# A change to a kernel

A Trainium2 kernel in raw Bass. Each change is traced through the code before it is run; then its result is given, and at the end why.

## The inputs

From the reference program:

~~~python
D_MODEL = 2048
BATCH = 1
SEQ = 256
DEPTH = 1
D_MIX = D_MODEL
D_FOURIER = D_MIX // 2
N_FOURIER_GROUPS = 4
FOURIER_GROUP = D_FOURIER // N_FOURIER_GROUPS
D_MLSTM = D_MIX - D_FOURIER
N_MLSTM_HEADS = 4
HEAD_V = D_MLSTM // N_MLSTM_HEADS
HEAD_QK = HEAD_V // 2
D_QK = N_MLSTM_HEADS * HEAD_QK
N_GATES = 4 * N_MLSTM_HEADS
D_IN = D_FOURIER + 2 * D_QK + 2 * D_MLSTM + N_GATES
CHUNK = 64
D_FF = 5632
CONV_W = 3
N_MOD = 6
EPS = 1e-6
M_INIT = -1e30
SSM_WIDTH = 1024
SSM_GROUP = 16
SSM_GROUPS = SSM_WIDTH // SSM_GROUP
SSM_STATE = 64
DT_MIN = 1e-3
DT_MAX = 1e-1
N_HEADS = 16
N_KV = 4
HEADS_PER_KV = N_HEADS // N_KV
HEAD_DIM = 64
CMP_LEN = 32
CMP_STRIDE = 16
CMP_HID = 256
SEL_BLOCK = 64
N_SEL = 16
WINDOW = 512
Q_BLOCK = 128
SEL_FORCE = 1e4
NEG_INF = -1e30
N_BUCKETS = 32
MAX_DIST = 1024
Q_COLS = N_HEADS * HEAD_DIM
KV_COLS = N_KV * HEAD_DIM
NSA_GATE_COLS = 3 * N_HEADS
IN_COLS = SSM_WIDTH + Q_COLS + 6 * KV_COLS + NSA_GATE_COLS + 2 * D_MODEL
def setup_inputs(seed=0):
    out = dict(first_inputs(seed))
    for name, value in second_inputs(seed + 1).items():
        if name != "x":
            out[name + "_2"] = value
    return out
def setup_inputs(seed=0):
    import zlib
    import numpy as np
    out = dict(_drawn_inputs(seed))
    spreads = {}
    factors = {'norm1_w': 6.776,
     'mlstm_norm_w': 8.0,
     'norm2_w': 7.417,
     'b_conv': 7.484,
     'ssm_a_re_2': 200.0,
     'cmp_pos_2': 6.415,
     'ffn2_post_g_2': 3.473,
     'ssm_a_im_2': 31.44,
     'ssm_log_dt_2': 33.72,
     'ssm_b_re_2': 43.624,
     'ssm_b_im_2': 43.52,
     'ssm_c_re_2': 43.784,
     'ssm_c_im_2': 43.64}
    for name, (base, spread) in spreads.items():
        noise = np.random.default_rng([zlib.crc32(name.encode()), seed]).standard_normal(out[name].shape)
        drawn = base * np.exp(spread * noise) if base else spread * noise
        out[name] = jnp.asarray(drawn.astype(out[name].dtype))
    for name, factor in factors.items():
        out[name] = (out[name] * factor).astype(out[name].dtype)
    return out
~~~

## The kernel

This version passes the check below. Parts that the changes do not touch are left out, as marked.

~~~python
import math
from contextlib import ExitStack
import numpy as np
import concourse.bass as bass
from concourse import mybir
F32 = mybir.dt.float32
F32R = mybir.dt.float32r
ACT = mybir.ActivationFunctionType
ALU = mybir.AluOpType
AX = mybir.AxisListType
ds = bass.ds
P = 128
T = 256
MT = T // P
D = 2048
# ... lines 16 to 20 left out
EPS = 1e-6
UNIT = 2048
SLOTS = 4
HALF = 1024
# ... lines 25 to 29 left out
NH, NKV, DH = 16, 4, 64
TILE_CHUNK = (*range(22), 24, 25)
V_IN2 = 22 * P
NCMP = 15
NEG = -1e30
# ... lines 35 to 40 left out
    def then(self, ins):
        self.n += 1
        ins.then_inc(self.sem, 1)
        self.eng.wait_ge(self.sem, self.n)
# ... lines 45 to 47 left out
        for part, (_, chunks) in enumerate(PARTS):
# ... lines 49 to 54 left out
    plan, unit, split = {"ada": (0, 0, ADA)}, ADA, 0
    for name, n, n_split in order:
        plan[name] = (unit, split, n)
# ... lines 58 to 83 left out
def build(nc, I, out):
    plan = stream_plan()
# ... lines 86 to 90 left out
    def sb(name, cols, dt=F32, at=None, parts=P):
        at = here[0] if at is None else at
        t = nc.alloc_sbuf_tensor_at(name, [parts, cols], dt, offset=at)
        here[0] = max(here[0], at + (4 * cols + 31) // 32 * 32)
        return t
    stage = sb("stage", SLOTS * UNIT)
    w_hi = sb("w_hi", 2 * UNIT, F32R)
    w_lo = sb("w_lo", 2 * UNIT, F32R)
    XT = here[0]
# ... lines 100 to 102 left out
    x_nat = sb("x_nat", MT * D)
    OV = here[0]
    hid_hi = sb("hid_hi", 24 * T, F32R)
    hid_lo = sb("hid_lo", 24 * T, F32R)
    FN = here[0]
    f_nat = sb("f_nat", MT * D)
    RB = here[0]
    row = sb("row", D)
    ident = sb("ident", P)
    cols = sb("cols", 6 * P)
# ... lines 113 to 118 stand in the diff
    turn = sb("turn", 2 * 512)
    conv_a = sb("conv_a", 2 * T)
# ... lines 121 to 163 left out
    strips = sb("strips", NH * T, at=FN)
# ... lines 165 to 180 left out
    vc_blk = sb("vc_blk", 4 * T, at=OV + 4096)
    here[0] = VC + 4 * T
# ... lines 183 to 193 stand in the diff
    live = sb("live", 1)
# ... lines 195 to 197 left out
    bc = sb("bc", 2 * ST * 16, at=OV + 28672)
    bn = sb("bn", 2 * 512, at=OV + 32768)
# ... lines 200 to 215 left out
    ps = ctx.enter_context(nc.psum_tensor("ps", [P, 8 * 512], F32))
# ... lines 217 to 223 stand in the diff
    late_in = [sem(f"late_in{s}") for s in range(4)]
    hi_made = sem("hi_made")
    split_made = sem("split_made")
    split_used = sem("split_used")
# ... lines 228 to 231 left out
    names = """const_in tab_in tab_ready raw_turned cols_made c_in csilu_made mod_made x_in
        ada_used mod_summed late_acc mod_turned norm_ssq norm_var norm_std norm_xhat norm_rs piece_made norm_turned norm_scaled norm_hi norm_done
        tile_copied rows_taken wg_in wg_split_hi wg_split g_rows g_rows_copied g_made g_copied
        dft_in four1 four1_copied four2 four2_even four2_copied four2_hi mix_lo
        gt_made f_dve f_act ec_made ec_copied
# ... lines 237 to 243 stand in the diff
        s5_in p_act p_dve bn_made bt_made bt_copied cw_made
# ... lines 245 to 247 left out
    S = {n: sem(n) for n in names}
    sg_sent = [sem(f"sg_sent{s}") for s in range(4)]
    N_SMALL, N_S5 = 7, 8
# ... lines 251 to 255 left out
    def bank(b, a=0, n=512, parts=P):
        return ps[0:parts, b * 512 + a:b * 512 + a + n]
    def chunk(t, k, m=None):
        t, at = (t[0], 2 * k * T + t[1]) if isinstance(t, tuple) else (t, k * T)
# ... lines 260 to 266 left out
    def slot(s):
        return stage[:, s * UNIT:(s + 1) * UNIT]
# ... lines 269 to 272 left out
    C_F1, C_MP = 2 * P + 88, 2 * P + 104
# ... lines 274 to 280 stand in the diff
    QUARTER_AT = {1: 0, 2: 1, 4: 2, 6: 3, 8: 4}
    X_SPAN = ((0, HALF), (HALF, 512), (HALF + 512, 512))
    def span(p, m):
        a, n = X_SPAN[p]
        return slice(m * D + a, m * D + a + n)
# ... lines 286 to 289 left out
    def _(sp):
# ... lines 291 to 388 left out
        load("vr", 4, 1, value_rows(I["w_in_2"]))
# ... lines 390 to 396 stand in the diff
                sp.wait_ge(split_made, plan["gg"][1] + (i * 4 + u - SLOTS + 1))
                sp.dma_start(dst, src).then_inc(landed[u], 16)
                if u % 2:
                    h = i * 2 + u // 2
                    sp.dma_start(rev_dram[ds(h, 1)],
                                 rev_rows[ds(h, 1), :].unsqueeze(1).to_broadcast([1, P, 384])).then_inc(S["rev_spread"], 16)
# ... lines 403 to 440 left out
    def _(pool):
        link = Steps(pool, pool_step)
# ... lines 443 to 463 left out
        for dst, src in loads:
# ... lines 465 to 499 left out
        def spread_row(src, at=0):
# ... lines 501 to 540 left out
        for c in range(2):
            for k in range(2):
                pool.dma_start(w2[:, c * P + k * DH:c * P + (k + 1) * DH], I["cmp_k_w2_2"][c * P:(c + 1) * P, :]).then_inc(S["small_in"], 16)
        pool.dma_start(w2[:, 2 * P:3 * P].rearrange("p (c n) -> p c n", n=DH),
                       I["cmp_v_w2_2"].rearrange("(c p) n -> p c n", p=P)).then_inc(S["small_in"], 16)
        for k in range(2):
# ... lines 547 to 559 stand in the diff
                           I[n].rearrange("(j g) p c -> (g p) j c", g=2)).then_inc(S["s5_in"], 16)
        def load_c(half):
# ... lines 562 to 585 left out
        for pr in range(16):
# ... lines 587 to 595 left out
            pool.tensor_tensor(part[0], part[0], part[1], ALU.subtract)
# ... lines 597 to 599 left out
                spread_b((pr + 3) // 2)
            if pr == 5:
# ... lines 602 to 609 stand in the diff
        pool.wait_ge(split_used, plan["gg"][1] + 34)
        for s in range(4):
            pool.wait_ge(sg_sent[s], 16 * 8)
        return_gates(sg_a, 0, 4, 0)
# ... lines 614 to 620 stand in the diff
                       bass.AP(rev_dram.tensor, 127, [[383, P], [P * 384, NH], [1, T]])).then_inc(S["strips_in"], 16)
        pool.wait_ge(S["sg_in"], 32)
        return_gates(sg_a, 8, 8, 8)
        pool.wait_ge(split_used, plan["mix"][1] + 9)
# ... lines 625 to 627 left out
        pool.wait_ge(split_used, plan["mix"][1] + 18)
        pool.dma_start(x_nat[:, :], x_dram).then_inc(S["x_in"], 16)
        pool.wait_ge(split_used, plan["wo"][1] + 10)
# ... lines 631 to 635 left out
        at = m * HALF + n * 512
# ... lines 637 to 670 left out
    def up_phase(eng, split, s2, s3, s1, chunks, split_down, pending=nothing, boundary=None, unroll=False,
                 middle=None, scaled=nothing, s0=nothing):
# ... lines 673 to 692 left out
        last = chunks - 2
# ... lines 694 to 709 left out
        at = s % 2 * 768 + e * 384 + m * P
# ... lines 711 to 724 left out
    def half_done(eng, name, half):
        eng.wait_ge(split_used, plan[name][1] + plan[name][2] // 2 * (half + 1) + 2)
    def head_squares(act, h):
        act.wait_ge(S["num_taken"], 2 * h + 2)
        for m in range(MT):
            if h + m:
                act.wait_ge(S["h_ssq"], 2 * h + m)
            act.activation(turn[:, 0:256], h_nat[:, m * 1024 + h * 256:m * 1024 + (h + 1) * 256], ACT.Square,
                           accum_out=stats[:, 8 + m * 4 + h:9 + m * 4 + h]).then_inc(S["h_ssq"], 1)
    def gate_rows(pe, n, b, wg):
        for k in range(KC):
            wh, wl = (w[:, k * n:(k + 1) * n] for w in wg)
# ... lines 737 to 749 left out
    def _(act):
        link = Steps(act, act_step)
        def split(name, per_body, i, u):
            first, before, _ = plan[name]
            earlier = first // SLOTS
            act.wait_ge(landed[u % SLOTS], (earlier + u // SLOTS + 1 + i * (per_body // SLOTS)) * 16)
            act.wait_ge(split_used, before + u + 1 + i * per_body)
            act.activation(w_hi[:, u % 2 * UNIT:(u % 2 + 1) * UNIT], slot(u % SLOTS), ACT.Copy).then_inc(hi_made, 1)
        def split_out(u):
            at = out_place(u)
            act.wait_ge(landed[at % SLOTS], (at // SLOTS + 1) * 16)
            act.wait_ge(split_used, 32 + u + 1)
            act.activation(w_hi[:, u % 2 * UNIT:(u % 2 + 1) * UNIT], slot(at % SLOTS), ACT.Copy).then_inc(hi_made, 1)
# ... lines 763 to 768 stand in the diff
            first, before, _ = plan["mix"]
            at = mix_place(g)
            act.wait_ge(landed[at % SLOTS], (first // SLOTS + at // SLOTS + 1) * 16)
            act.wait_ge(split_used, before + g + 1)
            act.activation(w_hi[:, g % 2 * UNIT:(g % 2 + 1) * UNIT], slot(at % SLOTS), ACT.Copy).then_inc(hi_made, 1)
        def square(part, col, count):
            if count:
                act.wait_ge(S["norm_ssq"], count)
            n = part.shape[1]
            act.activation(turn[:, 0:n] if n <= HALF else scrap[:, 0:n], part, ACT.Square,
                           accum_out=stats[:, col:col + 1]).then_inc(S["norm_ssq"], 1)
        def root(e, n=2):
            act.wait_ge(S["norm_var"], ROOT_AT[e] + 1)
            act.activation(stats[:, 20:20 + n], stats[:, 16:16 + n], ACT.Sqrt).then_inc(S["norm_std"], 1)
        def keep_gate_table():
            act.activation(stats[:, 31:32], ones_col[:, :], ACT.Silu)
        def keep_root_table():
            act.activation(stats[:, 31:32], ones_col[:, :], ACT.Sqrt)
        def square_pieces(e, src, p, first=0, step=2, place=None):
# ... lines 788 to 798 stand in the diff
        def norm_split(n):
            for g in range(8):
                act.wait_ge(S["norm_scaled"], 8 * n + g + 1)
                act.activation(duo(xt_hi, g), turned_duo(g), ACT.Copy).then_inc(S["norm_hi"], 1)
# ... lines 803 to 851 left out
        def ffn_rows(n, enter, after):
# ... lines 853 to 1014 left out
        def enter_ffn1(split):
# ... lines 1016 to 1023 left out
            scaled_hi(2, 6, C_F1)
            scaled_hi(2, 7, C_F1)
# ... lines 1026 to 1031 stand in the diff
                    square_pieces(e, f_nat, 0)
                    keep_root_table()
            return after
        def post_root(e):
            square_pieces(e, f_nat, 1)
            square_pieces(e, f_nat, 2)
            root(e)
# ... lines 1039 to 1055 left out
        def square_half(h):
            act.wait_ge(S["piece_made"], NEW_AT[6] + 4 * h + 4)
# ... lines 1058 to 1064 stand in the diff
                act.wait_ge(S["s5_in"], 16 * N_S5)
            else:
                act.wait_ge(S["cos_made"], pr)
            for e in range(2):
                last = act.activation(trig[:, e * T:(e + 1) * T], trow[:, :], ACT.Copy,
# ... lines 1070 to 1101 left out
        def values_out():
            act.wait_ge(split_used, plan["vr"][1] + 6)
            for m in range(MT):
                act.activation(pt2[:, 22 * T:28 * T].rearrange("p (x n) -> p x n", n=T)[:, m:m + 5:4],
                               bank(2 + m).rearrange("p (b n) -> p b n", b=2), ACT.Copy).then_inc(S["vn_copied"], 1)
        def send_gate(t):
            act.wait_ge(S["tile_copied"], 32 + t - 4 + 1)
# ... lines 1109 to 1123 stand in the diff
                split_values(t)
            elif 4 <= t < 28:
# ... lines 1126 to 1175 left out
        mix = plan["mix"][1]
# ... lines 1177 to 1212 left out
        for i in range(NH + 2):
            if i < NH:
                act.wait_ge(S["sc_max"], i + 1)
                for e in range(2):
                    for m in range(MT):
                        x = 4 * i + 2 * e + m
                        part = soft_part(i, e, m)
                        last = act.activation(part, part, ACT.Exp, scale=-1.0, bias=sm[:, 64 + x:65 + x],
                                              accum_out=sm[:, 128 + x:129 + x])
# ... lines 1222 to 1260 left out
    def _(dve):
        link = Steps(dve, dve_step)
        dve.sem_inc(S["hid_made"], 2)
        dve.sem_inc(S["pair_d1"], 2)
        dve.sem_inc(S["pair_sum"], 2)
        def split(name, per_body, i, u):
            before = plan[name][1]
            dve.wait_ge(hi_made, before + u + 1 + i * per_body)
            part = slice(u % 2 * UNIT, (u % 2 + 1) * UNIT)
            dve.tensor_tensor(w_lo[:, part], slot(u % SLOTS), w_hi[:, part].bitcast(F32),
                              ALU.subtract).then_inc(split_made, 1)
        def split_out(u):
            dve.wait_ge(hi_made, 32 + u + 1)
            part = slice(u % 2 * UNIT, (u % 2 + 1) * UNIT)
# ... lines 1275 to 1281 stand in the diff
            dve.tensor_tensor(w_lo[:, part], slot(mix_place(g) % SLOTS), w_hi[:, part].bitcast(F32),
                              ALU.subtract).then_inc(split_made, 1)
        def rest(dst, src, hi, signal):
            dve.tensor_tensor(dst, src, hi.bitcast(F32), ALU.subtract).then_inc(signal, 1)
        def total(e, groups, parts):
            dve.wait_ge(S["norm_ssq"], SSQ_AT[e] + groups * parts)
            link.then(dve.tensor_reduce(stats[:, 12:12 + groups],
                                        stats[:, 0:groups * parts].rearrange("p (a b) -> p a b", b=parts), AX.X, ALU.add))
        def mean_square():
            dve.tensor_scalar(stats[:, 16:18], stats[:, 12:14], 1.0 / D, EPS, ALU.mult, ALU.add).then_inc(S["norm_var"], 1)
        def inverse(e, n=2):
            dve.wait_ge(S["norm_std"], ROOT_AT[e] + 1)
            dve.reciprocal(stats[:, 24:24 + n], stats[:, 20:20 + n]).then_inc(S["norm_rs"], 1)
            dve.wait_ge(S["norm_rs"], ROOT_AT[e] + 1)
# ... lines 1296 to 1311 left out
        def scaled_lo(n, g, gain):
            dve.wait_ge(S["norm_hi"], 8 * n + g + 1)
            for k in range(2):
                c = 2 * g + k
                last = dve.scalar_tensor_tensor(out=chunk(xt_lo, c), in0=bank(turn_bank(n, g), k * T, T),
                                                scalar=cols[:, gain + c:gain + c + 1], in1=chunk(xt_hi, c).bitcast(F32),
                                                op0=ALU.mult, op1=ALU.subtract)
            last.then_inc(S["norm_done"], 1)
        def spread_rs(col):
            for m in range(MT):
                last = dve.tensor_scalar(diag[:, m * P:(m + 1) * P], ident[:, :], stats[:, col + m:col + m + 1], None, ALU.mult)
            last.then_inc(S["diag_made"], 1)
        def quarter_done(e, p, m, name):
            if p == 2 and m == 1:
                half_done(dve, name, 1)
            else:
                dve.wait_ge(S["quarter"], 3 * QUARTER_AT[e] + 2 * p + m - 1)
        def rows_of(p, m, swapped=False):
            if p == 0:
                return rows_cols(0, m, swapped=swapped)
            return rows_cols(1, m, p - 1, 512, swapped)
# ... lines 1333 to 1349 left out
        def take_post(e, p, fresh=False, name=None):
            for m in range(MT):
                if name:
                    quarter_done(e, p, m, name)
                dst = f_nat[:, span(p, m)]
                if fresh:
                    ins = dve.tensor_copy(dst, rows_of(p, m, e != 6))
                else:
                    ins = dve.tensor_tensor(dst, dst, rows_of(p, m, e != 6), ALU.add)
                ins.then_inc(S["piece_made"], 1)
            dve.wait_ge(S["piece_made"], PIECE_AT[e] + 2 * p + 2)
            if p != 1:
                dve.sem_inc(S["rows_taken"], 1)
# ... lines 1363 to 1369 left out
        def post_tail(e, n_rows, weight, name, fresh=False):
            for p in (1, 2):
                take_post(e, p, fresh, name)
            weigh_post(e, 1, n_rows, (0,))
            total(e, 2, 3)
            mean_square()
            weigh_post(e, 1, n_rows, (1,))
            inverse(e)
            link.then(dve.tensor_scalar(stats[:, 28:30], stats[:, 24:26], weight, None, ALU.mult))
            if e == 6:
                dve.wait_ge(S["x_in"], 64)
            new_x(e, 0)
            if e == 6:
                return
            weigh_rest(e, n_rows)
        def weigh_rest(e, n_rows):
            weigh_post(e, 2, n_rows)
            dve.sem_inc(S["row_used"], 1)
        def new_x(e, q):
            for m in range(MT):
                at = slice(m * D + q * 512, m * D + (q + 1) * 512)
                dve.scalar_tensor_tensor(out=x_nat[:, at], in0=f_nat[:, at], scalar=stats[:, 28 + m:29 + m],
                                         in1=x_nat[:, at], op0=ALU.mult, op1=ALU.add).then_inc(S["piece_made"], 1)
            dve.wait_ge(S["piece_made"], NEW_AT[e] + 2 * q + 2)
# ... lines 1394 to 1558 left out
        dve.tensor_scalar(stats[:, 16:18], stats[:, 0:2], 1.0 / D, EPS, ALU.mult, ALU.add).then_inc(S["norm_var"], 1)
# ... lines 1560 to 1642 left out
        link.then(dve.scalar_tensor_tensor(out=two(lfrow[:, :]), in0=fgates, scalar=0.0,
                                           in1=two(crow[:, :]), op0=ALU.min, op1=ALU.subtract))
# ... lines 1645 to 1779 left out
                dve.sem_inc(S["rows_taken"], 1)
# ... lines 1781 to 1784 left out
            dve.sem_inc(S["rows_taken"], 1)
            dve.sem_inc(S["x_made"], 1)
            dve.sem_inc(S["row_used"], 1)
# ... lines 1788 to 1800 left out
                dve.sem_inc(S["rows_taken"], 1)
# ... lines 1802 to 1822 left out
        def enter_ffn1(split):
# ... lines 1824 to 1828 left out
            dve.sem_inc(S["rows_taken"], 1)
            dve.sem_inc(S["row_used"], 1)
# ... lines 1831 to 1836 left out
        def beside_ffn1(v):
            if v == 5:
                total(2, 4, 3)
                link.then(dve.tensor_scalar(stats[:, 16:20], stats[:, 12:16], 1.0 / D, None, ALU.mult))
                link.then(dve.tensor_scalar(stats[:, 16:18], stats[:, 16:18], EPS, None, ALU.add))
                dve.scalar_tensor_tensor(out=stats[:, 18:20], in0=stats[:, 16:18], scalar=EPS, in1=stats[:, 18:20],
                                         op0=ALU.mult, op1=ALU.add).then_inc(S["norm_var"], 1)
            elif v == 6:
# ... lines 1845 to 1853 stand in the diff
                    half_done(dve, name, 0)
                    take_post(e, 0)
                elif u == 14:
# ... lines 1857 to 1863 stand in the diff
        def rates():
# ... lines 1865 to 1896 left out
        def angle(pr):
            dve.wait_ge(S["turn_made"], pr + 1)
            link.then(dve.tensor_scalar(ct[:, :], trig[:, :], ROUND, None, ALU.add))
            dve.scalar_tensor_tensor(out=trig[:, :], in0=ct[:, :], scalar=ROUND, in1=trig[:, :],
                                     op0=ALU.subtract, op1=ALU.subtract).then_inc(S["ang_made"], 1)
            dve.wait_ge(S["ang_made"], pr + 1)
        def make_c(c):
            dve.wait_ge(S["cc_made"], c + 1)
# ... lines 1905 to 1911 stand in the diff
            t = [ct[:, k * P:(k + 1) * P] for k in range(4)]
# ... lines 1913 to 1915 left out
            tt(t[0], t[0], t[1], ALU.subtract)
# ... lines 1917 to 1959 left out
            dve.tensor_copy(swp[64:128, br * 512:(br + 1) * 512], src[0:64, :]).then_inc(S["swapped"], 1)
        def blocks(x, groups):
# ... lines 1962 to 1972 left out
            if g == NKV - 1:
# ... lines 1974 to 1991 stand in the diff
                split("in2", 0, 0, t - 4)
# ... lines 1993 to 2083 left out
        split_glu(5)
# ... lines 2085 to 2098 stand in the diff
            v = scores_of(m)
            dve.wait_ge(S["cs_exp"], m + 1)
            rs = sm[:, 32 + 16 * m:48 + 16 * m]
            link.then(dve.tensor_reduce(rs, v, AX.X, ALU.add))
# ... lines 2103 to 2107 left out
            dve.tensor_tensor(v, v, wide(rs), ALU.mult).then_inc(S["cs_done"], 1)
        split_glu(7)
# ... lines 2110 to 2116 stand in the diff
        for i in range(NH + 2):
            br, hp = i % 2, i // 2
            if i < NH:
# ... lines 2120 to 2200 left out
                    dve.sem_inc(S["x_made"], 1)
# ... lines 2202 to 2212 left out
    def _(pe):
# ... lines 2214 to 2227 left out
        def tile_unit(name, per_body, i, u, dst, xh=xt_hi, xl=xt_lo, k0=0, n=KC, w0=0, waits=True, done=True,
# ... lines 2229 to 2232 left out
            for k in range(n):
                if norm_index is not None and k % 2 == 0:
                    pe.wait_ge(S["norm_done"], 8 * norm_index + k // 2 + 1)
                wh, wl = (w[:, at + k * P:at + (k + 1) * P] for w in (w_hi, w_lo))
# ... lines 2237 to 2242 left out
        def pair_tile(split_index, tile, dst, xh, xl, b, ks=range(8), done=True):
            pe.wait_ge(split_made, split_index + 1)
            at = b * UNIT + tile * P
            for k in ks:
                wh, wl = (w[:, at + k * T:at + k * T + P] for w in (w_hi, w_lo))
# ... lines 2248 to 2252 left out
        def rows_half(name, per_half, half, u0, split0, xh=xt_hi, xl=xt_lo, swapped=False, hid_base=None,
                      units=None, ready=None, quarters=False, after=nothing):
            for c in units or range(per_half):
# ... lines 2256 to 2261 left out
                if quarters and c == per_half - 1:
                    for n in range(2):
                        for m in range(MT):
                            dst = rows_cols(half, m, n, 512, swapped)
                            for kk in range(2):
                                k, at = 2 * c + kk, u % 2 * UNIT + kk * HALF + n * 512
                                wh, wl = (w[:, at:at + 512] for w in (w_hi, w_lo))
# ... lines 2269 to 2273 left out
                for kk in range(2):
                    k = 2 * c + kk
                    for m in range(MT):
# ... lines 2277 to 2279 left out
                        for n in range(2):
                            wh, wl = (w[:, at + n * 512:at + (n + 1) * 512] for w in (w_hi, w_lo))
                            pe.matmul(rows_cols(half, m, n, 512, swapped), a, wh, start=st, stop=False)
                            pe.matmul(rows_cols(half, m, n, 512, swapped), a, wl, start=False, stop=False)
                        for n in range(2):
                            wh = w_hi[:, at + n * 512:at + (n + 1) * 512]
# ... lines 2286 to 2301 left out
        def norm(n, groups=range(8)):
            if n == 0:
                pe.wait_ge(S["norm_xhat"], 2)
            elif n in (1, 3):
                pe.wait_ge(S["diag_made"], (n + 1) // 2)
# ... lines 2307 to 2314 stand in the diff
                if n == 2:
                    pe.wait_ge(S["piece_made"], PIECE_AT[2] + (4 if g < 4 else 8 if g < 6 else 12))
                elif n == 4:
                    pe.wait_ge(S["piece_made"], NEW_AT[6] + 2 * (g // 2) + 2)
                for k in range(2):
                    for m in range(MT):
                        c = 2 * g + k
                        if n == 0:
                            dst = bank(4 + k, g % 2 * T + m * P, P)
                        elif n == 1:
                            dst = bank(4 + 2 * (g % 2) + k, m * P, P)
                        else:
                            dst = bank(turn_bank(n, g), k * T + m * P, P)
                        part = src[:, m * D + c * P:m * D + (c + 1) * P]
                        if n in (1, 3):
                            last = pe.matmul(dst, part, diag[:, m * P:(m + 1) * P], start=True, stop=True)
                        else:
                            last = pe.transpose(dst, part, ident[:, :])
                last.then_inc(S["norm_turned"], 1)
        def tile_part(name, u, dst, ks, norm_index, done=False):
            pe.wait_ge(split_made, plan[name][1] + u + 1)
            for k in ks:
                if k % 2 == 0:
                    pe.wait_ge(S["norm_done"], 8 * norm_index + k // 2 + 1)
                last = wide_steps(dst, u % 2 * UNIT, [k])
            if done:
                last.then_inc(split_used, 1)
        def keep_busy(b, count):
# ... lines 2343 to 2357 stand in the diff
                name = f"up{n}{part}"
                if part:
                    pe.wait_ge(S["rows_taken"], 2 * rows_index[f"down{n}0"] + 1)
# ... lines 2361 to 2390 left out
        def ffn_rows(n, between=nothing):
            norm_index = NORM_OF[n]
            for part, (f0, chunks) in enumerate(PARTS):
                up, down = f"up{n}{part}", f"down{n}{part}"
                hid0 = n * FC + f0 + 2
                def unit(v):
                    j, u = divmod(v, 8)
                    pe.wait_ge(split_made, plan[up][1] + v + 1)
                    for kk in range(4):
                        k, at = 4 * (u // 2) + kk, v % 2 * UNIT + kk * 512
                        wh, wl = (w[:, at:at + 512] for w in (w_hi, w_lo))
# ... lines 2402 to 2434 left out
                for half in range(2):
                    pe.wait_ge(S["hid_made"], hid0 + 4 * (BLOCKS[part] - 1 + half))
                    rows_half(down, chunks // 2, half, half * chunks // 2, before + half * chunks // 2, hid_hi, hid_lo,
                              swapped=part == 1, hid_base=hid0, quarters=part == 1 and half == 1,
# ... lines 2439 to 2641 left out
        def norm_ffn1(u):
            if u < 2:
# ... lines 2644 to 2650 stand in the diff
                if c:
                    pe.wait_ge(S["cw_made"], c)
# ... lines 2653 to 2695 left out
        def value_unit(u):
            pe.wait_ge(split_made, plan["vr"][1] + u + 1)
            for kk in range(4):
# ... lines 2699 to 2705 stand in the diff
                    last = pe.matmul(bank(2 + m), chunk(xt_lo, k, m), wh, start=False, stop=k == KC - 1)
            last.then_inc(split_used, 1)
# ... lines 2708 to 2713 stand in the diff
                if t < 28:
                    tile_unit("in2", 0, 0, t - 4, dst)
                else:
                    tile_unit("gg", 0, 0, t - 28, dst)
            if t == 3:
                pe.wait_ge(S["small_in"], 16 * N_SMALL)
# ... lines 2720 to 2740 left out
        mix = plan["mix"][1]
# ... lines 2742 to 2873 left out
        pair_tile(wo, 1, bank(4, 0, T), po_hi, po_lo, 0, range(7), done=False)
# ... lines 2875 to 2899 left out
def constants():
# ... lines 2901 to 2912 left out
    def onehot(dist):
        d = np.maximum(dist, 0)
        far = 16 + (np.log(np.maximum(d, 1).astype(np.float32) / np.float32(16)) / np.float32(math.log(64))
                    * np.float32(16)).astype(np.int32)
        bucket = np.where(d < 16, d, np.minimum(far, 31))
        oh = np.zeros((33, dist.size), np.float32)
        oh[np.where(dist >= 0, bucket, 32), np.arange(dist.size)] = 1
        return oh
# ... lines 2921 to 2927 stand in the diff
        "k_ident": np.eye(P, dtype=np.float32),
        "k_dft1": np.concatenate([cos[:, :P + 1], sin[:, 1:P]], 1).astype(np.float32),
        "k_dft2": np.concatenate([cos[:, :P + 1], sin[:, 1:P]], 1).astype(np.float32),
# ... lines 2931 to 2947 left out
def declare(nc, arrays):
    I = {}
    for name, a in arrays.items():
        I[name] = nc.dram_tensor(f"in_{name}", a.shape, mybir.dt.from_np(a.dtype), kind="ExternalInput").ap()
        if name in _LAYERED:
            I[name] = I[name][0]
    return I, nc.dram_tensor("out_x", (1, T, D), F32, kind="ExternalOutput").ap()
# ... lines 2955 to 2963 left out
~~~

## The check

Each version is built for the chip and then run in the instruction-level simulator with its race detector on. The run must end, and the outputs must be finite and agree with the reference within bounds. A version can fail by a data race, a semaphore race, a deadlock, NaN or inf, wrong values, a read of memory that it has not written, or a refusal by the build. The simulator fills memory that was never written with NaN and refuses most reads of bytes that still belong to an earlier tile.

## Change 1, to the kernel above

~~~diff
--- before.py
+++ after.py
@@ -113,6 +113,7 @@
     mod = sb("mod", 96)
     scale_cols = sb("scale_cols", 2 * KC)
     csilu = sb("csilu", KC)
+    cross = sb("cross", 32)
     bgate = sb("bgate", 4)
     stats = sb("stats", 32)
     TT = here[0]
@@ -183,11 +184,10 @@
     w2 = sb("w2", 2 * P + P, at=SEL)
     cmp_s = sb("cmp_s", 2 * 512, at=RB)
     cmp_t = sb("cmp_t", NKV * T, at=OV + 32768)
-    biasc = sb("biasc", 2 * 240, at=RB + 6144)
     oh_rev = sb("oh_rev", 384, at=OV + 20480, parts=33)
-    oh_fwd = sb("oh_fwd", 512, at=OV + 22016, parts=33)
     rev_sb = sb("rev_sb", 384, at=OV + 45056, parts=16)
-    bias_sb = sb("bias_sb", 480, at=OV + 46592)
+    v0_hi = sb("v0_hi", UNIT, F32R, at=OV)
+    v0_lo = sb("v0_lo", UNIT, F32R, at=OV + 8192)
     relb = sb("relb", 16, parts=33)
     pos2 = sb("pos2", P, at=SEL + 1536, parts=32)
     pos_t = sb("pos_t", 32)
@@ -217,7 +217,6 @@
     gates_dram = nc.dram_tensor("gates_scratch", [2, D], F32).ap()
     rev_rows = nc.dram_tensor("rev_rows", [16, 384], F32).ap()
     rev_dram = nc.dram_tensor("rev_scratch", [16, P, 384], F32).ap()
-    bias_dram = nc.dram_tensor("bias_scratch", [P, 480], F32).ap()
     x_dram = nc.dram_tensor("x_scratch", [P, MT * D], F32).ap()
     sg_dram = nc.dram_tensor("sg_scratch", [2 * KC, P, T], F32).ap()
     landed = [sem(f"landed{s}") for s in range(SLOTS)]
@@ -237,7 +236,7 @@
         bcast_made score_made arg_made exp_made pt_made num_made num_taken h_ssq h_done
         ym_turned ym_copied ym_hi row_in row_used to_dram side_in
         pair_e1 pair_d1 pair_e2 pair_d2 pair_e3 hid_made conv_step x_made out_done
-        swapped vn_copied oh_in rev_made rev_copied rev_out rev_spread strips_in biasc_made
+        swapped vn_copied oh_in rev_made rev_copied rev_out rev_spread strips_in weighed
         quarter diag_made hid_turned small_in pos_made pos_copied raw_made hn_gelu ht_made ht_copied kv_made
         kv_copied cs_made cs_max cs_exp cs_done ct_made ct_copied sc_made sc_max sc_exp sc_scaled
         pt_turned pt_copied av_made pair_sum on_hi on_lo
@@ -274,7 +273,8 @@
     C_F2 = 3 * P + 88
     C_CB, C_ARE = 4 * P, 4 * P + 88
     C_AIM, C_LDT = 5 * P, 5 * P + 32
-    SSQ_AT = {0: 0, 1: 2, 2: 8, 4: 20, 5: 26, 6: 30, 7: 36, 8: 40}
+    SSQ_AT = {0: 0, 1: 2, 2: 8, 4: 20, 6: 36, 7: 42, 8: 46}
+    F_SQ = ((24, 25), (28, 29), (32, 33))
     ROOT_AT = {0: 0, 1: 1, 2: 2, 4: 3, 5: 4, 6: 5, 7: 6, 8: 7}
     PIECE_AT = {1: 0, 2: 6, 4: 18, 6: 32, 8: 46}
     NEW_AT = {4: 24, 6: 38, 8: 52}
@@ -390,7 +390,7 @@
         load("in2", 4, 5, tiles(I["w_in_2"]))
         load("in2", 4, 1, last_tiles(I["w_in_2"]), 20)
         gate_tiles = tiles(I["w_in_2"], GA_IN2)
-        sp.wait_ge(S["rev_out"], 32)
+        sp.wait_ge(S["rev_out"], 16)
         with sp.Fori(0, 8) as i:
             for u in range(4):
                 (dst, src), = gate_tiles(i, u)
@@ -547,13 +547,11 @@
             pool.dma_start(pos2[:, k * DH:(k + 1) * DH], I["cmp_pos_2"]).then_inc(S["small_in"], 16)
         pool.wait_ge(split_used, plan["up11"][1] + 2)
         pool.dma_start(oh_rev[:, :], I["k_oh_rev"]).then_inc(S["oh_in"], 16)
-        pool.dma_start(oh_fwd[:, :], I["k_oh_fwd"]).then_inc(S["oh_in"], 16)
         pool.dma_start(relb[0:32, :], I["rel_bias_2"]).then_inc(S["oh_in"], 16)
         pool.dma_start(live[:, :], I["k_live"]).then_inc(S["oh_in"], 16)
         pool.wait_ge(S["x_made"], 4)
         pool.dma_start(x_dram, x_nat[:, :]).then_inc(S["to_dram"], 16)
         pool.wait_ge(S["rev_copied"], 1)
-        pool.dma_start(bias_dram, bias_sb[:, :]).then_inc(S["rev_out"], 16)
         pool.dma_start(rev_rows, rev_sb[:, :]).then_inc(S["rev_out"], 16)
         for v, n in enumerate(("ssm_b_re_2", "ssm_b_im_2")):
             pool.dma_start(bc[:, v * 512:(v + 1) * 512].rearrange("p (j c) -> p j c", c=16),
@@ -602,8 +600,6 @@
                 pool.wait_ge(S["cc_made"], 4)
                 load_c(1)
         pool.wait_ge(S["y_made"], 16)
-        pool.wait_ge(S["rev_out"], 32)
-        pool.dma_start(biasc[:, :], bias_dram).then_inc(S["small_in"], 16)
         def return_gates(to, first, count, at):
             pool.dma_start(to[:, at * T:(at + count) * T].rearrange("p (k n) -> p k n", n=T),
                            sg_dram[first:first + count].rearrange("k p n -> p k n")).then_inc(S["sg_in"], 16)
@@ -614,7 +610,7 @@
         pool.wait_ge(split_used, plan["mix"][1] + 4)
         pool.wait_ge(S["glu_a"], 1)
         return_gates(sg_a, 4, 4, 4)
-        pool.wait_ge(split_used, plan["mix"][1] + 6)
+        pool.wait_ge(split_used, plan["mix"][1] + 5)
         pool.wait_ge(S["cw_made"], 8)
         pool.wait_ge(S["rev_spread"], 16 * NH)
         pool.dma_start(strips[:, :].rearrange("p (h x) -> p h x", h=NH),
@@ -763,6 +759,9 @@
         def split_values(u):
             first, before, _ = plan["vr"]
             act.wait_ge(landed[u], (first // SLOTS + 2) * 16)
+            if u == 0:
+                act.activation(v0_hi[:, :], slot(u), ACT.Copy).then_inc(hi_made, 1)
+                return
             act.wait_ge(split_used, before + u + 1)
             act.activation(w_hi[:, u % 2 * UNIT:(u % 2 + 1) * UNIT], slot(u), ACT.Copy).then_inc(hi_made, 1)
         def split_glu(g):
@@ -788,11 +787,22 @@
             for m in range(MT):
                 act.wait_ge(S["piece_made"], PIECE_AT[e] + step * p + m + 1 + first // 3)
                 square(src[:, span(p, m)], first + 3 * m + p, SSQ_AT[e] + (step * p + first // 3 if place is None else place) + m)
-        def square_new(e):
-            for h in range(2):
-                act.wait_ge(S["piece_made"], NEW_AT[e - 1] + 4 * h + 4)
-                for m in range(MT):
-                    square(x_nat[:, m * D + h * HALF:m * D + (h + 1) * HALF], 2 * m + h, SSQ_AT[e] + 2 * h + m)
+        def square_sum(part, kind, m, q, count):
+            act.wait_ge(S["norm_ssq"], SSQ_AT[4] + count)
+            at = 8 * kind + 4 * m + q
+            act.activation(turn[:, 0:part.shape[1]], part, ACT.Square,
+                           accum_out=cross[:, at:at + 1]).then_inc(S["norm_ssq"], 1)
+        def square_old():
+            act.wait_ge(S["x_made"], 3)
+            for m in range(MT):
+                for h in range(2):
+                    square_sum(x_nat[:, m * D + h * HALF:m * D + (h + 1) * HALF], 0, m, h, 2 * m + h)
+        def square_post(p, m):
+            act.wait_ge(S["piece_made"], PIECE_AT[4] + 2 * p + m + 1)
+            square(f_nat[:, span(p, m)], 3 * m + p, F_SQ[p][m])
+        def square_weighed(p, m, count):
+            act.wait_ge(S["weighed"], 2 * p + m + 1)
+            square_sum(f_nat[:, span(p, m)], 2, m, p, count)
         def second_tile(e):
             act.wait_ge(S["norm_rs"], ROOT_AT[e] + 1)
             act.activation(f_nat[:, D:2 * D], x_nat[:, D:2 * D], ACT.Copy, scale=stats[:, 25:26]).then_inc(S["norm_xhat"], 1)
@@ -1026,6 +1036,18 @@
             square_pieces(2, f_nat, 1, 6, 4, 8)
             split(4)
             square_pieces(2, f_nat, 2, 6, 4, 10)
+        def after_post4(u):
+            if u == 10:
+                square_old()
+            elif u == 13:
+                square_post(0, 0)
+                square_post(0, 1)
+            elif u == 16:
+                square_weighed(0, 0, 6)
+                square_weighed(0, 1, 7)
+                keep_root_table()
+            elif u == 19:
+                split_values(0)
         def after_post(e):
             def after(u):
                 if u == 13:
@@ -1058,7 +1080,7 @@
             for m in range(MT):
                 square(x_nat[:, m * D + h * HALF:m * D + (h + 1) * HALF], 2 * m + h, SSQ_AT[7] + 2 * h + m)
         ffn(0, enter_ffn0, after_ffn0)
-        ffn_rows(1, enter_ffn1, after_post(4))
+        ffn_rows(1, enter_ffn1, after_post4)
         pc = lambda i: par[:, i * ST:(i + 1) * ST]
         def turns(pr):
             if pr == 0:
@@ -1109,15 +1131,19 @@
             act.dma_start(sg_dram[t - 28], chunk(sg_out, t % 4)).then_inc(sg_sent[t % 4], 16)
         for t in range(60):
             if t == 0:
-                split_values(0)
-                post_root(4)
+                square_post(1, 0)
+                square_post(1, 1)
+                square_weighed(1, 0, 10)
+                square_weighed(1, 1, 11)
+                square_post(2, 0)
+                square_post(2, 1)
+                square_weighed(2, 0, 14)
+                root(4)
+                act.wait_ge(S["rev_made"], 1)
+                act.activation(rev_sb[:, :], bank(6, 0, 384, 16), ACT.Copy).then_inc(S["rev_copied"], 1)
+                square_weighed(2, 1, 15)
+                root(5)
                 split_values(1)
-                square_new(5)
-                root(5)
-                act.wait_ge(S["rev_made"], 1)
-                act.activation(rev_sb[:, :], bank(6, 0, 384, 16), ACT.Copy)
-                act.wait_ge(S["biasc_made"], 1)
-                act.activation(bias_sb[:, :], bank(7, 0, 480), ACT.Copy).then_inc(S["rev_copied"], 1)
                 for g in range(8):
                     scaled_hi(3, g, C_MP)
             elif 1 < t < 4:
@@ -1275,7 +1301,11 @@
             dve.tensor_tensor(w_lo[:, part], slot(out_place(u) % SLOTS), w_hi[:, part].bitcast(F32),
                               ALU.subtract).then_inc(split_made, 1)
         def split_values(u):
-            split("vr", 0, 0, u)
+            if u == 0:
+                dve.wait_ge(hi_made, plan["vr"][1] + 1)
+                dve.tensor_tensor(v0_lo[:, :], slot(0), v0_hi[:, :].bitcast(F32), ALU.subtract).then_inc(split_made, 1)
+            else:
+                split("vr", 0, 0, u)
         def split_glu(g):
             dve.wait_ge(hi_made, plan["mix"][1] + g + 1)
             part = slice(g % 2 * UNIT, (g % 2 + 1) * UNIT)
@@ -1845,9 +1875,81 @@
                 inverse(2, 4)
             elif v in (7, 8):
                 m = v - 7
+                if m == 0:
+                    link.then(dve.memset(cross[:, :], 0.0))
+                    for k in range(MT):
+                        link.then(dve.memset(cross[:, 4 * k + 2:4 * k + 3], D * EPS))
                 link.then(dve.tensor_scalar(x_nat[:, m * D:(m + 1) * D], f_nat[:, m * D:(m + 1) * D],
                                             stats[:, 24 + m:25 + m], None, ALU.mult))
                 dve.sem_inc(S["x_made"], 1)
+        def take_piece(p, m):
+            quarter_done(4, p, m, "down11")
+            dst = f_nat[:, span(p, m)]
+            dve.tensor_tensor(dst, dst, rows_of(p, m, True), ALU.add).then_inc(S["piece_made"], 1)
+        def weigh_piece(p, m):
+            a, n = X_SPAN[p]
+            dve.wait_ge(S["norm_ssq"], F_SQ[p][m] + 1)
+            part = f_nat[:, span(p, m)]
+            dve.tensor_tensor(part, part, row[:, a:a + n], ALU.mult).then_inc(S["weighed"], 1)
+            dve.wait_ge(S["weighed"], 2 * p + m + 1)
+        def cross_piece(p, m):
+            a, n = X_SPAN[p]
+            for k in range(n // 512):
+                at = m * D + a + 512 * k
+                c = 8 + 4 * m + (3 if k else p)
+                link.then(dve.tensor_tensor_reduce(conv_a[:, :], x_nat[:, at:at + 512], f_nat[:, at:at + 512],
+                                                   1.0, 0.0, ALU.mult, ALU.add, cross[:, c:c + 1]))
+        def after_post4(u):
+            if u == 11:
+                half_done(dve, "down11", 0)
+                take_post(4, 0)
+                dve.wait_ge(S["row_in"], 16 * 4)
+            elif u in (14, 15):
+                weigh_piece(0, u - 14)
+                cross_piece(0, u - 14)
+            elif u == 19:
+                split_values(0)
+        def mixer_border():
+            take_piece(1, 0)
+            take_piece(1, 1)
+            weigh_piece(1, 0)
+            cross_piece(1, 0)
+            weigh_piece(1, 1)
+            take_piece(2, 0)
+            cross_piece(1, 1)
+            take_piece(2, 1)
+            dve.wait_ge(S["piece_made"], PIECE_AT[4] + 6)
+            dve.sem_inc(S["rows_taken"], 1)
+            weigh_piece(2, 0)
+            cross_piece(2, 0)
+            dve.wait_ge(S["norm_ssq"], F_SQ[2][1] + 1)
+            link.then(dve.tensor_reduce(stats[:, 12:14], stats[:, 0:6].rearrange("p (a b) -> p a b", b=3), AX.X, ALU.add))
+            mean_square()
+            weigh_piece(2, 1)
+            inverse(4)
+            r1 = stats[:, 28:30]
+            link.then(dve.tensor_scalar(r1, stats[:, 24:26], 0.5, None, ALU.mult))
+            cross_piece(2, 1)
+            dve.sem_inc(S["row_used"], 1)
+            dve.wait_ge(S["norm_ssq"], SSQ_AT[4] + 16)
+            sums, a = cross[:, 24:30], cross[:, 30:32]
+            link.then(dve.tensor_reduce(sums, cross[:, 0:24].rearrange("p (a b) -> p a b", b=4), AX.X, ALU.add))
+            link.then(dve.tensor_tensor(a, sums[:, 4:6], r1, ALU.mult))
+            link.then(dve.scalar_tensor_tensor(out=a, in0=sums[:, 2:4], scalar=2.0, in1=a, op0=ALU.mult, op1=ALU.add))
+            link.then(dve.tensor_tensor(a, a, r1, ALU.mult))
+            link.then(dve.tensor_tensor(a, a, sums[:, 0:2], ALU.add))
+            dve.tensor_scalar(stats[:, 16:18], a, 1.0 / D, EPS, ALU.mult, ALU.max).then_inc(S["norm_var"], 1)
+            new_x(4, 0)
+            inverse(5)
+            spread_rs(24)
+            new_x(4, 1)
+            for g in range(8):
+                if g in (2, 4):
+                    new_x(4, g // 2 + 1)
+                if g == 4:
+                    dve.sem_inc(S["x_made"], 1)
+                    split_values(1)
+                scaled_lo(3, g, C_MP)
         def after_post(e, n_rows, name):
             def after(u):
                 if u == 11:
@@ -1857,7 +1959,7 @@
                     weigh_post(e, 0, n_rows)
             return after
         ffn(0, enter_ffn0, after_ffn0)
-        ffn_rows(1, enter_ffn1, after_post(4, 4, "down11"), beside_ffn1)
+        ffn_rows(1, enter_ffn1, after_post4, beside_ffn1)
         pc = lambda i: par[:, i * ST:(i + 1) * ST]
         a_im = cols[:, C_AIM:C_AIM + ST]
         tt = lambda o, a, b, op: dve.tensor_tensor(o, a, b, op)
@@ -1905,7 +2007,7 @@
             if c:
                 dve.wait_ge(S["y_made"], 2 * c)
             else:
-                dve.wait_ge(S["rev_out"], 32)
+                dve.wait_ge(S["rev_out"], 16)
             cr, ci = bank(5, 0, P), bank(5, P, P)
             f = [pc(14 + v)[:, 4 * c:4 * c + 4].unsqueeze(2).to_broadcast([P, 4, 32]) for v in range(2)]
             b3 = lambda a: a.rearrange("p (j n) -> p j n", n=32)
@@ -1974,18 +2076,7 @@
                 last.then_inc(S["raw_made"], 1)
         for t in range(60):
             if t == 0:
-                split_values(0)
-                post_tail(4, 4, 0.5, "down11")
-                for q in range(1, 4):
-                    new_x(4, q)
-                dve.sem_inc(S["x_made"], 1)
-                split_values(1)
-                total(5, 2, 2)
-                mean_square()
-                inverse(5)
-                spread_rs(24)
-                for g in range(8):
-                    scaled_lo(3, g, C_MP)
+                mixer_border()
             elif 1 < t < 4:
                 split_values(t)
             elif 4 <= t < 28:
@@ -2085,14 +2176,21 @@
         glu_rest(1)
         glu_first(2)
         split_glu(6)
-        dve.wait_ge(S["small_in"], 16 * (N_SMALL + 1))
+        dve.wait_ge(S["small_in"], 16 * N_SMALL)
+        dve.wait_ge(S["strips_in"], 16)
+        near = strips[:, :].rearrange("p (h x) -> p h x", h=NH)
         for m in range(MT):
             v = scores_of(m)
             mx = sm[:, m * 16:(m + 1) * 16]
             wide = lambda a: a.unsqueeze(2).to_broadcast([P, NH, NCMP])
             dve.wait_ge(S["cs_made"], m + 1)
-            link.then(dve.tensor_tensor(v, bank(4 + m, 0, T).rearrange("p (h i) -> p h i", i=16)[:, :, 0:NCMP],
-                                        biasc[:, m * 240:(m + 1) * 240].rearrange("p (i h) -> p h i", h=NH), ALU.add))
+            seen = NCMP if m else 7
+            if seen < NCMP:
+                link.then(dve.memset(v[:, :, seen:NCMP], NEG))
+            x0 = 159 - P * m
+            link.then(dve.tensor_tensor(v[:, :, 0:seen],
+                                        bank(4 + m, 0, T).rearrange("p (h i) -> p h i", i=16)[:, :, 0:seen],
+                                        near[:, :, x0:x0 + 16 * (seen - 1) + 1:16], ALU.add))
             link.then(dve.tensor_reduce(mx, v, AX.X, ALU.max))
             dve.tensor_tensor(v, v, wide(mx), ALU.subtract).then_inc(S["cs_max"], 1)
         for m in range(MT):
@@ -2110,7 +2208,6 @@
         glu_rest(2)
         glu_first(3)
         split_glu(8)
-        dve.wait_ge(S["strips_in"], 16)
         def out_lo(hp):
             dve.wait_ge(S["on_hi"], hp + 1)
             rest(chunk(po_lo, hp), out_bank(hp), chunk(po_hi, hp), S["on_lo"])
@@ -2307,8 +2404,10 @@
             for g in groups:
                 if n == 1 and g >= 2:
                     pe.wait_ge(S["norm_hi"], 8 * n + g - 1)
-                if n == 3 and g == 2:
-                    pe.wait_ge(S["rev_copied"], 1)
+                if n == 3:
+                    pe.wait_ge(S["piece_made"], NEW_AT[4] + 2 * (g // 2) + 2)
+                    if g == 2:
+                        pe.wait_ge(S["rev_copied"], 1)
                 if n > 2 and g >= 4:
                     pe.wait_ge(S["norm_done"], 8 * n + g - 3)
                 src = f_nat if n in (0, 2) else x_nat
@@ -2343,15 +2442,10 @@
             for _ in range(count):
                 pe.matmul(bank(b), hid_hi[:, 0:P], hid_hi[:, 0:512], start=True, stop=True)
         def bias_rows():
-            pe.wait_ge(S["oh_in"], 64)
+            pe.wait_ge(S["oh_in"], 48)
             pe.wait_ge(S["rows_taken"], 2 * rows_index["down11"] + 1)
             pe.matmul(bank(6, 0, 384, 16), relb[:, :], oh_rev[:, :], start=True, stop=True).then_inc(S["rev_made"], 1)
-            for m in range(MT):
-                for i in range(NCMP):
-                    a = 255 + P * m - 16 * i - 31
-                    last = pe.matmul(bank(7, m * 240 + i * 16, 16), oh_fwd[:, a:a + P], relb[:, :],
-                                     start=True, stop=True)
-            last.then_inc(S["biasc_made"], 1)
+            keep_busy(5, 34)
         def ffn(n):
             for part, (f0, chunks) in enumerate(PARTS):
                 q0 = n * FC + f0
@@ -2644,7 +2738,7 @@
                 norm(2, range(4 + 2 * u, 6 + 2 * u))
         ffn_rows(1, norm_ffn1)
         bias_rows()
-        norm(3)
+        norm(3, range(4))
         def bring(pr):
             c = pr // 2
             if pr % 2:
@@ -2699,7 +2793,7 @@
                 k, at = 4 * u + kk, u % 2 * UNIT + kk * 512
                 if kk % 2 == 0:
                     pe.wait_ge(S["norm_done"], 8 * 3 + k // 2 + 1)
-                wh, wl = (w[:, at:at + 512] for w in (w_hi, w_lo))
+                wh, wl = (w[:, at:at + 512] for w in ((w_hi, w_lo) if u else (v0_hi, v0_lo)))
                 for m in range(MT):
                     pe.matmul(bank(2 + m), chunk(xt_hi, k, m), wh, start=k == 0, stop=False)
                     pe.matmul(bank(2 + m), chunk(xt_hi, k, m), wl, start=False, stop=False)
@@ -2708,6 +2802,8 @@
         for t in range(60):
             if t < 4:
                 value_unit(t)
+                if t < 2:
+                    norm(3, range(4 + 2 * t, 6 + 2 * t))
             else:
                 pe.wait_ge(S["tile_copied"], 32 + t - 4 - 2)
                 dst = bank(TILE_BANK[(t - 4) % 3], 0, T)
@@ -2921,7 +3017,6 @@
     rows = np.arange(P)
     return {
         "k_oh_rev": onehot(255 - np.arange(384)),
-        "k_oh_fwd": onehot(np.arange(512) - 255),
         "k_live": (rows >= 31).astype(np.float32)[:, None],
         "k_trow": np.tile(np.arange(T, dtype=np.float32), (P, 1)),
         "k_cmask": (rows[:, None] // 64 == np.arange(32)[None] // 16).astype(np.float32),
~~~

### Trace

1. The hunks in order:
   - `cross` (32 columns) added. `biasc`, `oh_fwd`, `bias_sb` and `bias_dram` removed. `v0_hi` placed at `OV`, `v0_lo` at `OV + 8192`.
   - Semaphore `biasc_made` becomes `weighed`. `SSQ_AT` loses 5 and moves 6, 7, 8; `F_SQ` added.
   - SP, pool and DVE counts: `rev_out` 32 to 16, `small_in` down by one load, strips gate `mix` + 6 to + 5.
   - ACT: value unit 0 goes to `v0_hi`; new `square_sum`, `square_old`, `square_post`, `square_weighed`; `after_post4`; new t == 0 body.
   - DVE: unit 0 to `v0_lo`, memset of `cross`, piecewise take, weigh and cross, `mixer_border`, compressed bias read from `strips`.
   - PE: `piece_made` waits in norm 3, `oh_in` 48, `keep_busy(5, 34)`, norm 3 split around value units 0 and 1, unit 0 weights from `v0_*`.
   - Constants: `k_oh_fwd` removed.

2. Space: `cross` adds 128 bytes and the other new tensors alias old ones. The total cannot be formed and growth is small. Columns of `cross`: kind 0 uses 4m + {0,1}, with 4m + 2 preset to `D * EPS`. Kind 1 uses 8 + 4m + {0,3,1,2}: p = 0 has two 512 pieces, at 0 and 3. Kind 2 uses 16 + 4m + {0,1,2}. The rest are zero from the memset. The memset is linked before the `x_made` increment of v == 7, and `square_old` waits `x_made` 3, so every column is written before it is read.

3. Is the formula right? a = (S2·r1 + 2·S1)·r1 + S0, which is the squared norm of x + r1·f, plus D·EPS. Scaling by 1/D gives mean + EPS, and the `max` with EPS only bounds it below. This agrees with the old mean square.

4. Does `norm_ssq` count consistently? Entry is 20. `square_old` counts 0..3 reach 24. `F_SQ[0]` 24 and 25 reach 26; weighed 6 and 7 reach 28. `F_SQ[1]` 28 and 29 reach 30; weighed 10 and 11 reach 32. `F_SQ[2]` 32 and 33 reach 34; weighed 14 and 15 reach 36. `SSQ_AT[6]` = 36 agrees, and DVE waits `SSQ_AT[4] + 16` = 36. `turn` holds 1024 columns, enough for the widest square, and each square waits for the previous one.

5. Can ACT and DVE block each other at t == 0? ACT needs pieces 3 and 4; DVE supplies them first. DVE `weigh_piece(1, 0)` needs 29, which ACT gives after piece 3. ACT then needs `weighed` 3 and 4; DVE gives 4 before `take_piece(2, 0)`, whose quarter comes from PE. ACT needs pieces 5 and 6, then `weighed` 5; DVE's `weigh_piece(2, 0)` needs 33, given by `square_post(2, 0)`. Its stats reduce needs 34, given by `square_post(2, 1)`. `root(4)` follows `mean_square`. `rev_made` depends on PE only. `weighed` 6 precedes the final wait on 36. No cycle appears.

6. PE against DVE at the border: `norm(3, range(4))` needs `diag_made` from `spread_rs` and `new_x` 0 and 1, both before DVE's first `scaled_lo`. `value_unit(0)` reads groups 0 and 1. Groups 4 and 5 need `new_x(4, 2)`, issued at g == 2. `value_unit(1)` needs `split_values(1)`, issued at DVE g == 4 after low parts 0..3. Groups 6 and 7 need `new_x(4, 3)`, also issued at g == 4. This closes.

7. The compressed bias. A strip element at partition p, column x is reversed-row entry 127 - p + x, distance 128 + p - x. The needed distance is 128m + p - 16i - 31, so x = 159 - 128m + 16i, as coded. For m = 0, i up to 6 reads x = 255; for m = 1, i up to 14 reads 255. Both stay inside 256. For m = 0, i = 7 the distance is at most 127 - 112 - 31 < 0, so the `NEG` memset is right. `strips_in` is waited before the read. What else uses FN at the `mix` + 5 gate is left out.

8. Now `v0_hi`. `OV = here[0]` is immediately followed by `hid_hi = sb("hid_hi", 24 * T, F32R)`, so `v0_hi` is `hid_hi` columns 0..2047 (chunks 0..7) and `v0_lo` is columns 2048..4095 (chunks 8..15). ACT writes `v0_hi` at u == 19 of `down11`. Do the down matmuls still read these? The position of the half takes (`half_done` at u == 11) fits 20 units, ten per half, two hidden chunks each. ACT's split of unit 19 waits `split_used, before + u + 1`; with the two-buffer offset (also in `half_done`'s + 2), units 0..17 have finished. Units 18 and 19 are c = 8 and 9 and read chunks 16..19. Those readers are clear.

9. Is there a later reader of `hid_hi` chunks 0 and 1? The same diff adds `keep_busy(5, 34)` at the end of `bias_rows`, whose body is `pe.matmul(bank(b), hid_hi[:, 0:P], hid_hi[:, 0:512], start=True, stop=True)`. It reads bytes OV to OV + 2047, exactly the front of `v0_hi`. ACT's write is `act.activation(v0_hi[:, :], slot(u), ACT.Copy).then_inc(hi_made, 1)`, gated only by `landed[0]` and what ACT passed earlier.

10. Does anything order that write before these reads? PE's last split wait is for unit 19. DVE raises it after ACT's `hi_made` for unit 19, and ACT issues the `v0_hi` copy later. PE first waits for unit 0's split in `value_unit(0)`, after `bias_rows` and `norm(3, range(4))`. `bias_rows` waits `oh_in` 48, pool loads gated by `up11`, and `rows_taken, 2 * rows_index["down11"] + 1`.

11. Which take does that last wait need? `take_post` adds one for p = 0 and `mixer_border` one after p = 2, so two per row product. The form 2·index + 1 names the first half, as in the `down{n}0` wait before the next up phase. That increment comes at DVE u == 11, before ACT's copy at 19. Had it been the second half, DVE's `split_values(0)`, which waits `hi_made`, would precede it and order the pair. The definition of `rows_index` is left out, but the bias banks being free after the first, swapped half favours the first reading.

12. The reverse order, reads before write, would need ACT to wait on something PE does after `keep_busy`. ACT at u == 19 waits only for unit 17 and the landings in slots 3 and 0. The 34 matmuls begin right after unit 19 while ACT may be writing. The Trainium skill (architecture overview) states that engines run independent streams and synchronize only through semaphores, so unsynchronized access to shared memory is a hazard. The product in bank 5 is thrown away, so values would survive, but the accesses remain unordered.

13. The remaining places: `keep_busy` on bank 5 and norm 3's writes there share PE's order. `rev_sb` at OV + 45056 is `hid_lo` chunk 20, outside the 20 chunks of part 1. `oh_rev` at OV + 20480 is `hid_hi` chunk 20. The three `oh_in` loads give 48, and `rev_out` has one store, 16.

14. Weighing: arithmetic, counts and border handshakes close. The PE read of `hid_hi[:, 0:512]` in `keep_busy` against ACT's `v0_hi` write has no semaphore between them on the likely reading of `rows_taken`. The forecast is a data race in SBUF, with the hidden index definition the main doubt.

Verdict before the run: it fails with a data race (chance of passing: 24 in 100).

### Result

The version failed with a data race.

~~~text
RaceCondition: Single-core race (core 0)
READ(hid_hi_54) without proper synchronization with prior op WRITE(v0_hi_138) which is Activation instruction #737, but this READ is only synchronized with Activation instructions through #736.
Prior Instruction I-3375 : ACT Activation wait:S[landed0]>=1536 out=[dt.float32r@v0_hi_138_set:[[2048, 128], [1, 2048]]] in=[dt.float32@stage_49_set:[[8192, 128], [1, 2048]], 0, 1, 0] func=ActivationFunctionType.Copy  update:S[hi_made]++1
Current Instruction I-15963 :  PE Matmult out=[dt.float32@ps_set+2560:[[4096, 128], [1, 512]]] in=[dt.float32r@hid_hi_54_set:[[6144, 128], [1, 512]], dt.float32r@hid_hi_54_set:[[6144, 128], [1, 128]]] start_tensor_calc=True stop_tensor_calc=True tile_size=(128, 128) tile_position=(0, 0) 
~~~

## Trying a fix

Steps 9 to 12 found it: I-3375 is ACT's unit-0 write to `v0_hi`; I-15963 is `keep_busy(5, 34)` reading `hid_hi[:, 0:512]`, with ACT ordered only through #736. The repair makes `bias_rows` await unit 0's split before those reads.

~~~diff
--- before.py
+++ after.py
@@ -2446,4 +2446,5 @@
             pe.wait_ge(S["rows_taken"], 2 * rows_index["down11"] + 1)
             pe.matmul(bank(6, 0, 384, 16), relb[:, :], oh_rev[:, :], start=True, stop=True).then_inc(S["rev_made"], 1)
+            pe.wait_ge(split_made, plan["vr"][1] + 1)
             keep_busy(5, 34)
         def ffn(n):
~~~

The awaited DVE increment follows `hi_made` from the reported ACT write, so the reads come after it. DVE reaches `split_values(0)` at u == 19 without needing `bias_rows`, and the same count is already awaited in `value_unit(0)`; no deadlock appears. No count or space changes. The remaining risk is a second fault that this one hid, above all other users of the bytes at `OV` or the strips gate at `mix` + 5. Chance of passing: 77 in 100.

The patched version read memory that it had not written, or went out of bounds.

~~~text
RuntimeError: Attempt to read data for sbuf tensor hid_hi_54 (id: 11) accessed memory that's potentially conflicting with
  - v0_hi_138 (line 93, 
~~~

### A second try, on top of the first

The race is no longer reported, but the patch fell short: it ordered the write and left the read on the old tensor. The message says a read of `hid_hi_54` touches memory that may conflict with `v0_hi_138`; it is cut after that and names no instruction. `hid_hi` and `v0_hi` both start at `OV`, and `keep_busy` reads `hid_hi[:, 0:512]`, the first 2048 bytes of each partition. The added wait puts that read after ACT's write of `v0_hi`, so the bytes belong to the new tensor; the reader is therefore likely `keep_busy(5, 34)`. The repair must keep the wait and name the tensor that holds the bytes. A source argument to `keep_busy` does this; `v0_hi` has the same dtype and 2048 columns, and the other calls keep `hid_hi`. `value_unit` already reads `v0_hi` after the same count.

~~~diff
--- before.py
+++ after.py
@@ -2439,7 +2439,7 @@
             if done:
                 last.then_inc(split_used, 1)
-        def keep_busy(b, count):
+        def keep_busy(b, count, src=hid_hi):
             for _ in range(count):
-                pe.matmul(bank(b), hid_hi[:, 0:P], hid_hi[:, 0:512], start=True, stop=True)
+                pe.matmul(bank(b), src[:, 0:P], src[:, 0:512], start=True, stop=True)
         def bias_rows():
             pe.wait_ge(S["oh_in"], 48)
@@ -2447,5 +2447,5 @@
             pe.matmul(bank(6, 0, 384, 16), relb[:, :], oh_rev[:, :], start=True, stop=True).then_inc(S["rev_made"], 1)
             pe.wait_ge(split_made, plan["vr"][1] + 1)
-            keep_busy(5, 34)
+            keep_busy(5, 34, v0_hi)
         def ffn(n):
             for part, (f0, chunks) in enumerate(PARTS):
~~~

The reads now name the tensor whose bytes were written last, after the split count that follows ACT's write, so neither the race nor the stale-tensor refusal should return. Shapes, dtype, counts and space stay as they were, and bank 5's product is still discarded. The risks are a left-out `keep_busy` call that reads `hid_hi` after `v0_hi` is written, or a hidden fault in the later stages, such as the strips gate. Chance of passing: 80 in 100.

The patched version passed the check.

The run bears out the stale-name reading and shows no further fault in the simulator; the patched version was not run on a chip. The patch cures the race: the wait orders the filler after ACT's copy, and `v0_hi` names the bytes that it reads. It gives up the overlap of the filler with the split of unit 0, waiting for DVE's `v0_lo` too. The second try said that the repair must keep the wait, which is too strong: a filler that reads bytes whose writes by other engines are already ordered before or after it would need no such wait. The try also spoke of other `keep_busy` calls, but whether any exist is left out; the default `src=hid_hi` leaves any such call as it was.

## Why change 1 failed

Overlapping accesses on two engines, at least one of them a write, need to be ordered through semaphores; the race message applies this rule, and the Trainium skill's architecture overview states it. Before the change, unit 0 was split into `w_hi` and `w_lo` and `bias_rows` had no filler, so this pair did not exist.

The second refusal follows another rule, that of the check: once a newer tensor has been written over bytes, most reads under the old tensor's name are refused, even when they are ordered.

A chip would likely still give right values with the unrepaired change (not run): ACT's write is undisturbed by a read, and nothing printed uses the bank 5 products.

The trace in hindsight. The forecast was right, and by the real cause. Steps 9 and 10 decided it. One clause of step 5 is false: `rev_made` does not depend on PE only, because `bias_rows` first waits `oh_in`, raised by pool's loads, and `rows_taken`, raised by DVE, as step 10 itself says. The absence of a cycle stands, since DVE raises its share before it needs anything that ACT does after `rev_made`. Step 11 rested on a guess, since `rows_index` is left out; the message settles that the `rows_taken` wait did not cover the copy. Step 8 and the chunk claims of step 13 rested on an inferred count of 20 units with `PARTS` left out; the result does not test that count. The patched version runs the same border handshakes, bias slices and `norm_ssq` counts, which supports steps 3, 4, 6 and 7 and the outcome of step 5. The trace did not foresee that an ordered read under the name `hid_hi` would still be refused.

To carry over. When a change places a new buffer over an old one, check every reader of the old buffer against the new buffer's writes, added filler matmuls included. A read whose result is thrown away still needs ordering with the write, before or after it. Under this check, most reads ordered after the write must also name the tensor that now holds the bytes.
